# A change to a kernel

A Trainium2 kernel in raw Bass. Each change is traced through the code before it is run; then its result is given, and at the end why.

## The inputs

From the reference program:

~~~python
D_MODEL = 1024
BATCH = 1
SEQ = 512
DEPTH = 1
CHUNK = 64
GROUP_W = 512
N_GROUPS = 3
D_MIX = N_GROUPS * GROUP_W
H_A = 4
DH_A = GROUP_W // H_A
CONV_K = 4
POOL_WINDOWS = (2, 4, 8, 16)
N_POOL = len(POOL_WINDOWS)
DC_B = GROUP_W // N_POOL
H_C = 4
DH_C = GROUP_W // H_C
N_MEM = 256
EPS = 1e-6
_SIZES = (2 * GROUP_W, GROUP_W, GROUP_W, GROUP_W, 2 * H_A, GROUP_W, GROUP_W, GROUP_W, GROUP_W)
N_IN = sum(_SIZES)
_OFFS = tuple(int(v) for v in np.cumsum(_SIZES)[:-1])
SG_CHUNK = 128
SG_WIDTH = D_MODEL
SG_GROUPS = 8
SG_GROUP_DIM = SG_WIDTH // SG_GROUPS
GLA_HEADS = 4
GLA_KEY_DIM = D_MODEL // 2
GLA_VAL_DIM = D_MODEL
GLA_HEAD_K = GLA_KEY_DIM // GLA_HEADS
GLA_HEAD_V = GLA_VAL_DIM // GLA_HEADS
GLA_GATE_RANK = 16
GLA_GATE_TEMP = 16.0
GLA_CHUNK = 64
D_FF = 4 * D_MODEL
LN_EPS = 1e-5
DEEPNORM_ALPHA = (2.0 * DEPTH) ** 0.25
DEEPNORM_BETA = (8.0 * DEPTH) ** -0.25
D_IN = sum(SPLITS)
SPLIT_POINTS = [int(s) for s in np.cumsum(SPLITS)[:-1]]
def setup_inputs(seed=0):
    out = dict(first_inputs(seed))
    for name, value in second_inputs(seed + 1).items():
        if name != "x":
            out[name + "_2"] = value
    return out
def setup_inputs(seed=0):
    import zlib
    import numpy as np
    out = dict(_drawn_inputs(seed))
    spreads = {}
    factors = {'conv_b': 8.0,
     'mem_norm_g': 8.0,
     'b_in_2': 6.169,
     'sg_ln_g_2': 53.465,
     'sg_ln_b_2': 200.0,
     'sg_b_s_2': 6.223,
     'gla_w_gate2_2': 3.219,
     'gla_b_gate_2': 7.963,
     'gla_norm_g_2': 6.806,
     'ln1_b_2': 2.818,
     'ln2_b_2': 2.738,
     'pool_scale': 2.736,
     'mlstm_norm_g': 2.744}
    for name, (base, spread) in spreads.items():
        noise = np.random.default_rng([zlib.crc32(name.encode()), seed]).standard_normal(out[name].shape)
        drawn = base * np.exp(spread * noise) if base else spread * noise
        out[name] = __import__('jax').numpy.asarray(drawn.astype(out[name].dtype))
    for name, factor in factors.items():
        out[name] = (out[name] * factor).astype(out[name].dtype)
    return out
~~~

## The kernel

This version passes the check below. Parts that the changes do not touch are left out, as marked.

~~~python
import numpy as np
P = 128
S = 512
D = 1024
TT = S // P
KC = D // P
NMEM = 256
MT = NMEM // P
H = 4
GW = 512
RMS_EPS = 1e-6
LN_EPS = 1e-5
# ... lines 13 to 21 left out
DV = 256
# ... lines 23 to 41 left out
def block_list(a):
    w_in, w_kv, w_out = a["w_in"][0], a["w_mem_kv"][0], a["w_out"][0]
    w_in2, w_out2, w_ff1 = a["w_in_2"][0], a["w_out_2"][0], a["w_ff1_2"][0]
    def chunks(w):
        return w.rearrange("(k p) n -> p k n", p=P)
    blocks = []
    def fm(name, w, c0, width):
# ... lines 49 to 78 left out
def two_blocks(nc, a, out, x1_spill, m_spill, s_spill):
# ... lines 80 to 92 left out
    first = {name: of[0] for name, of in steps.items()}
# ... lines 94 to 104 left out
    RAW = [place(f"w_raw{i}", [P, 2048]) for i in range(2)]
    WH = [place(f"w_hi{i}", [P, 2048], f32r) for i in range(2)]
    WL = [place(f"w_lo{i}", [P, 2048], f32r) for i in range(2)]
    XS = top[0]
# ... lines 109 to 114 left out
    IDENT = place("ident", [P, P])
# ... lines 116 to 154 left out
    MEMH = at("mem_t_hi", [P, KC, NMEM], XS, f32r)
    MEML = at("mem_t_lo", [P, KC, NMEM], XS + 8 * K1, f32r)
    MEM = at("mem", [P, MT, D], A + 32 * K1)
    MEMT = at("mem_t", [P, KC, NMEM], A + 40 * K1)
# ... lines 159 to 190 left out
    XN = at("x_normed", [P, TT, D], A + 16 * K1)
# ... lines 192 to 197 left out
    KM = at("k_mem", [P, H, NMEM], A + 72 * K1 + 64)
    VM = at("v_mem", [P, MT, GW], A + 76 * K1 + 64)
    KML = at("k_mem_lo", [P, H, NMEM], A + 72 * K1 + 64, f32r)
    VML = at("v_mem_lo", [P, MT, GW], A + 76 * K1 + 64, f32r)
    KMH = at("k_mem_hi", [P, H, NMEM], A + 80 * K1 + 64, f32r)
# ... lines 203 to 207 left out
    VM_RAW = at("w_raw_vm0", [P, 2048], A + 64 * K1 + 64)
# ... lines 209 to 214 left out
    PROB = [at(f"probs{i}", [P, H, NMEM], A + 56 * K1 + 4 * K1 * i) for i in range(2)]
    UP = at("u_padded", [P, 4, PAD + S], A + 40 * K1)
# ... lines 217 to 233 left out
    R = at("r_silu", [P, KC, S], A + 56 * K1)
# ... lines 235 to 261 left out
    MH = [WH[0], at("w_hi3", [P, 2048], XS, f32r), WH[1]]
    ML_ = [WL[0], at("w_lo3", [P, 2048], XS + 8 * K1, f32r), WL[1]]
    MRAW = [at("w_raw2", [P, 2048], TURNED), RAW[0], RAW[1], at("w_raw3", [P, 2048], TURNED + 8 * K1)]
# ... lines 265 to 268 left out
    ML_ += [at(f"w_lo{i}", [P, 2048], A + o * K1, f32r) for i, o in ((4, 32), (5, 64))]
# ... lines 270 to 277 left out
    with ctx:
        bank = [ctx.enter_context(nc.psum_tensor(f"bank{b}", [P, 512], f32)) for b in range(8)]
        def sem(name):
            return ctx.enter_context(nc.semaphore(name))
        w_loaded = [sem(f"w_loaded{i}") for i in range(2)]
        w_hi, w_lo, w_used = sem("w_hi_done"), sem("w_lo_done"), sem("w_block_used")
        w0_loaded, w1_loaded = [sem(f"w_block0_quarter{i}_loaded") for i in range(2)], sem("w_block1_first_half_loaded")
        w_half_hi = sem("w_block1_to_4_first_half_hi")
        w0_hi, w0_lo = sem("w_block0_first_quarter_and_second_half_hi"), sem("w_block0_to_4_early_parts_lo")
# ... lines 287 to 300 left out
        ident_in, columns_in, tables_in, thin_in, fg_wg2_in = (
# ... lines 302 to 306 left out
        poolw_in, bv_in, ws_in, sg_in, vm0_loaded, ln_in = (sem(s + "_in") for s in
# ... lines 308 to 311 left out
        memt_in, mem_lo = [sem(f"mem_t_in{i}") for i in range(3)], sem("mem_t_lo")
        mem_diagonals, vm_scaled, ws_masked = (sem(s) for s in ("mem_diagonals", "vm_scaled", "w_s_masked"))
        x_normed, t_hi = (sem(s) for s in ("x_normed", "turned_hi"))
# ... lines 315 to 344 left out
            b, u = turn[key]
            eng.wait_ge(bank_free[b], u + 1)
        def quarters(t):
            return t.rearrange("p (a b) -> p a b", a=4)
        def slot_of(n):
            return 2 if n - 1 in PAIRED else OTHER_SLOT.get(n, n % 2)
        def weights(n, pair):
# ... lines 352 to 358 stand in the diff
        HI_0, LO_0 = len(blocks), len(blocks) - 1
        assert ff1_0 % 2 == 0
        WO, WO2 = first["w_out"], first["w_out2"]
        WO_SUMS = (M5, M3, M6, M7, M4)
        WO_LEFT = (M1, M2, M5, "m0", "m1", M3, M6, M7, M4)
        WO_LEFT_SLOT = (0, 1, 2, 3, 0, 1, 2, 1, 2)
        WO_SLOT = {M5: 0, M3: 1, M6: 0, M7: 1, M4: 0}
        GATES = first["q"]
        TURN_X = {3: (0, 1, 2, 3), 4: (4, 5, 6, 7)}
        ML = first["z_a"]
        AT = ML + 4
        Q = first["q2"]
        LOW = Q
        LV = first["a_v"]
        GO = LV + 2 * LEVELS
        SG = first["a_u"] + 4
# ... lines 375 to 418 left out
        def vo_slot(i):
# ... lines 420 to 422 left out
            return WH[s], WL[s]
# ... lines 424 to 446 left out
        def vo_key(i, t):
            return ("vo", i // 7, VO_FIRST.get(i % 7, i % 7), t)
# ... lines 449 to 451 left out
        def up_raw_tile(k, n):
            return RAW[n][:, 1024 * k:1024 * (k + 1)].rearrange("p (c f) -> p c f", c=4)
# ... lines 454 to 463 left out
        def ff1_bank(q, i):
            return bank[(2 if q % 2 == 0 else 5) + {P2: 1, P5: 2, P3: 2}.get(i, 0)]
# ... lines 466 to 474 left out
        def fm_key(name, c):
            return ("fm", steps[name][c // 2], c % 2)
        @block.tensor
        def _(pe):
            n_used = [0]
            def take(b, key):
                turn[key] = (b, uses[b])
                if uses[b]:
                    pe.wait_ge(bank_free[b], uses[b])
                uses[b] += 1
                return bank[b]
            def give(ins, key):
                ins.then_inc(bank_full[turn[key][0]], 1)
            def three(dst, lh, ll, rh, rl, start, stop, onto=False):
                pe.matmul(dst, lh, rh, start=start, stop=False, skip_group_check=onto)
                pe.matmul(dst, lh, rl, start=False, stop=False, skip_group_check=onto)
                return pe.matmul(dst, ll, rh, start=False, stop=stop, skip_group_check=onto)
            def fm_block(n, xh, xl, between=None, chunk_ready=None):
                wh, wlo = weights(n, (WH, WL))
                pe.wait_ge(w_lo, n + 1)
                for t in range(wh.shape[2] // P):
                    key = ("fm", n, t)
                    dst = take(t, key)[:, :]
                    for k in range(KC):
                        if chunk_ready and t == 0:
                            chunk_ready(k)
                        last = three(dst, wh[:, k, tile_of(t)], wlo[:, k, tile_of(t)], xh[:, k, :], xl[:, k, :],
                                     k == 0, k == KC - 1)
                    give(last, key)
# ... lines 504 to 507 left out
            def vo_product(i, between=None):
                wh, wl = (four_chunks(t) for t in vo_slot(i))
# ... lines 510 to 519 left out
                for t in range(2):
                    key, b = vo_key(i, t), VO_BANK[m] + t
                    if m in VO_FIRST or m == M4:
                        take(b, key)
                    for kk in range(4):
# ... lines 525 to 527 left out
                        last = three(bank[b][:, :], lh[:, kk, tile_of(t)], ll[:, kk, tile_of(t)], wh[:, kk, :], wl[:, kk, :],
# ... lines 529 to 531 left out
                    else:
                        give(last, key)
# ... lines 534 to 540 left out
            def fm_block_by_halves(n, name, done, turns):
                wh, wlo = weights(n, (WH, WL))
                pe.wait_ge(w_lo, n + 1)
                for half in range(2):
                    c = slice(half * S // 2, (half + 1) * S // 2)
                    for t in range(2):
                        key = ("fm", n, t)
                        if half == 0:
                            take(t, key)
                        for k in range(KC):
# ... lines 551 to 553 left out
                            last = three(bank[t][:, c], wh[:, k, tile_of(t)], wlo[:, k, tile_of(t)], TH[:, k, c], TL[:, k, c],
# ... lines 555 to 557 left out
                        if half:
                            give(last, key)
# ... lines 560 to 565 left out
            def tm_block(n, g, groups, lhs, tiles=TT, between=None):
                wh, wlo = weights(n, (WH, WL))
                by_halves = blocks[n][1] == "vm"
                if not by_halves:
                    pe.wait_ge(w_lo, n + 1)
                for j in range(tiles):
                    key = ("tm", n - g, j)
                    if g == 0:
                        take(2 + j, key)
                    for kk in range(4):
                        if by_halves and j == 0 and kk == 0: pe.wait_ge(w0_lo, n + 2)
                        if by_halves and j == 0 and kk == 2: pe.wait_ge(w_lo, n + 1)
                        xh, xl = lhs(kk)
                        last = three(bank[2 + j][:, :], xh[:, tile_of(j)], xl[:, tile_of(j)], wh[:, kk, :], wlo[:, kk, :],
# ... lines 580 to 582 left out
                    if g == groups - 1:
                        give(last, key)
# ... lines 585 to 593 left out
            def tm_pair(n, groups, e, own, turn_one=None, turns=None):
                w = [weights(n - 1 + b, (WH, WL)) for b in range(2)]
                x = [staged(0), staged(own)]
                n0 = n + 1 - groups
                for b, j in ((0, 0), (0, 1), (1, 0), (1, 1), (0, 2), (1, 2), (0, 3), (1, 3)):
                    g, key = groups - 2 + b, ("tm", n0, j)
                    if j == 0:
                        pe.wait_ge(w_lo, n + b)
                        pe.wait_ge(x_lo, e + b + 1)
                    if g == 0:
                        take(2 + j, key)
# ... lines 605 to 608 left out
                    if b:
                        give(last, key)
                    elif j == TT - 1:
# ... lines 612 to 623 left out
            def turn_four(src, b, key):
                dst = take(b, key)
                for i in range(4):
                    last = pe.transpose(dst[:, tile_of(i)], src(i), IDENT[:, :])
                give(last, key)
# ... lines 629 to 632 left out
            def mem_rows():
                pe.wait_ge(mem_diagonals, MT)
                dst = take(7, "mem_rows")
                for j in range(MT):
                    last = pe.matmul(dst[:, tile_of(j)], ONES[:, :], MROWS[:, j, :], start=True, stop=True)
                give(last, "mem_rows")
# ... lines 639 to 645 stand in the diff
                        take(b, key)
                    for k in range(k0, k1):
                        pe.wait_ge(mem_lo, k + 1)
                        last = three(bank[b][:, 0:NMEM], wh[:, k, tile_of(t)], wlo[:, k, tile_of(t)], MEMH[:, k, :], MEML[:, k, :],
                                     k == 0, k == KC - 1)
                    if k1 == KC:
# ... lines 652 to 657 stand in the diff
                    pe.wait_ge(x_normed, TT)
                    turn_four(lambda j: XN[:, j, tile_of(c)], 4 + c % 4, ("xT", c))
            def thin(i, key, c=slice(0, S)):
                pe.wait_ge(thin_lo, i + 1)
                w = THIN_W[i][:, :, :, :].rearrange("p k i c -> p k (i c)")
                if c.start == 0:
                    take(2 if i == 0 else 7, key)
# ... lines 665 to 668 left out
                if c.stop == S:
                    give(last, key)
            def gates():
                drained(pe, "thin_gates")
                dst = take(6, "gates")
                for j in range(TT):
                    last = pe.transpose(dst[:, 2 * THIN * j:2 * THIN * (j + 1)], GATES_T[:, tile_of(j)],
                                        IDENT[0:2 * THIN, 0:2 * THIN])
                give(last, "gates")
            def sum_f():
# ... lines 679 to 681 left out
                dst = take(6, "F")
# ... lines 683 to 686 left out
                give(last, "F")
            def g_rows():
                pe.wait_ge(g_done, 1)
                dst = take(1, "g_rows")
                for j in range(TT):
                    last = pe.transpose(dst[0:H, tile_of(j)], GG[:, j, :], IDENT[:, :])
                give(last, "g_rows")
            def m_columns():
                pe.wait_ge(m_done, 1)
                dst = take(0, "m_columns")
                for j in range(TT):
                    last = pe.transpose(dst[:, H * j:H * j + H], MROW[:, tile_of(j)], IDENT[0:H, 0:H])
                give(last, "m_columns")
            def mlstm_scores(h):
                pe.wait_ge(qk_done, 8 + h + 1)
                for i, b, c0, t0 in ((0, 2, 0, 0), (1, 3, 0, P), (2, 4, 0, 2 * P), (3, 4, 256, 2 * P)):
                    key, q = ("ms", h, b), h % 2
                    if i != 3:
                        take(b, key)
                    last = three(bank[b][:, c0:c0 + S - t0], MLKH[q][:, 1, tile_of(i)], MLKL[:, 4 + h, tile_of(i)],
                                 MLKH[q][:, 0, t0:S], MLKL[:, h, t0:S], True, True)
                    if i != 2:
                        give(last, key)
            def mlstm_sums(h):
# ... lines 711 to 717 left out
                for j in range(TT):
                    key, c = ("num", h, j // 2), j % 2 * (P + 1)
                    if j % 2 == 0:
                        dst = take(5 + j // 2, key)
# ... lines 722 to 724 left out
                    if j % 2:
                        give(last, key)
# ... lines 727 to 729 left out
            def mem_scores(j):
# ... lines 731 to 734 left out
                for i in range(2):
                    dst = take(2 + i, ("cs", j, i))
                    for h in (2 * i, 2 * i + 1):
                        q = (h % 2) * NMEM
                        last = three(dst[:, q:q + NMEM], QCH[:, h, tile_of(j)], QCL[:, h, tile_of(j)], KMH[:, h, :], KML[:, h, :],
                                     True, True)
                    give(last, ("cs", j, i))
# ... lines 742 to 745 left out
            def mem_values(pair):
# ... lines 747 to 750 left out
                for i in range(2):
                    dst = take(6 + i, ("yc", pair, i))
# ... lines 753 to 757 left out
                    give(last, ("yc", pair, i))
            def pool_mix():
                for g in range(4):
                    pe.wait_ge(pooled, POOLED_LO[g])
                    dst = take(2 + g, ("pool", g))
                    give(three(dst[:, :], POOLWH[:, g, :], POOLWL[:, g, :], UPD[:, g, :], UPDL[:, g, PAD:PAD + S], True, True), ("pool", g))
            def gate_logits():
                drained(pe, "thin_low")
                pe.wait_ge(gate2_lo, 1)
                for h in range(H):
                    dst = take(4 + h, ("lg", h))
                    give(pe.matmul(dst[:, :], WG2S[:, tile_of(h)], ALT[:, :], start=True, stop=True), ("lg", h))
            def gla_diagonal(h):
                pe.wait_ge(lv_qk, 2 + 5 * h)
                dst = take(h % 2, ("lv", -1, h))
                pe.matmul(dst[:, :], ONESR[:, :], QKPH[:, :], start=True, stop=False)
                give(pe.matmul(dst[:, :], ONESR[:, :], QKPL[:, :], start=False, stop=True), ("lv", -1, h))
            def gla_pairs(level, half):
                pe.wait_ge(lv_qk, level_count(level))
                if level == LEVELS - 1:
                    pe.wait_ge(lv_qk, LAST_LEVEL + 5 + half)
                    dst = take(6 + half, ("lv", level, half))
                    pe.matmul(dst[:, :], ONESR[:, :], QKLH[:, half * S:half * S + S], start=True, stop=False)
                    give(pe.matmul(dst[:, :], ONESR[:, :], QKLL[:, half * S:half * S + S], start=False, stop=True), ("lv", level, half))
                    return
                dst = take(6 + half, ("lv", level, half))
# ... lines 784 to 786 left out
                give(last, ("lv", level, half))
# ... lines 788 to 791 left out
            def gla_out(j):
# ... lines 793 to 800 left out
                for i in range(2):
                    dst = take(2 + i, ("o2", j, i))
# ... lines 803 to 808 left out
                    give(last, ("o2", j, i))
                if j < TT - 1:
                    for i in range(2):
                        dst = take(4 + i, ("kv", j, i))
# ... lines 813 to 815 left out
                        give(last, ("kv", j, i))
# ... lines 817 to 821 left out
            def sg_mix(i):
# ... lines 823 to 825 left out
                for g in (2 * i, 2 * i + 1):
                    dst = take(2 + g % 2, ("sg", g))
                    for j in range(TT):
                        last = pe.matmul(dst[:, tile_of(j)], VH[:, j, tile_of(g)], WST[:, g, :], start=True, stop=True)
                    give(last, ("sg", g))
# ... lines 831 to 834 left out
            def wo_product(x, w, b0, begin=False, onto=None, part=False, end=False, between=None):
                wh, wl = (four_chunks(t) for t in w)
                pe.wait_ge(x_lo, x + 1)
                lh, ll = wo_left(x)
                for t in range(2):
                    key = ("wo", b0, t)
                    if begin:
                        take(b0 + t, key)
                    if onto:
                        pe.wait_ge(onto[0], onto[1] + t)
                    for kk in range(4):
                        last = three(bank[b0 + t][:, :], lh[:, kk, tile_of(t)], ll[:, kk, tile_of(t)], wh[:, kk, :], wl[:, kk, :],
                                     begin and kk == 0, kk == 3, not begin)
                    if part: last.then_inc(vo_first, 1)
                    if end: give(last, key)
# ... lines 850 to 858 left out
            def w_out_products():
                block_w = {n: (WH[slot_of(n)], WL[slot_of(n)]) for n in range(WO, WO + 4)}
                sum_w = {i: (WH[s], WL[s]) for i, s in WO_SLOT.items()}
                pe.wait_ge(w_lo, WO + 1)
                wo_product(0, block_w[WO], 2, begin=True, part=True)
                wo_done[M1] = (vo_first, 8)
                pe.wait_ge(w_lo, WO + 2)
                wo_done[M2] = wo_product(1, block_w[WO + 1], 2, onto=(vo_copied, 7))
                pe.wait_ge(w_lo, WO + 3)
# ... lines 868 to 877 left out
                pe.wait_ge(w_lo, WO + 4)
                wo_product(3, block_w[WO + 3], 4, end=True)
                pe.wait_ge(vo_lo, wo_count(M7))
                wo_product(7, sum_w[M7], 6, onto=(vo_added, 7), part=True)
                wo_done[M7] = (vo_first, 14)
                wo_product(4, block_w[WO + 3], 6, onto=(vo_added, 9), end=True, between=lambda: turn_row("x1T", x1_done, 0))
                turn_row("x1T", x1_done, 1)
# ... lines 885 to 891 stand in the diff
                if n in (AT + 3, AT + 5): mem_values((n - AT - 3) // 2)
                if 0 <= n - AT < TT: mem_scores(n - AT)
                if 0 <= n - AT - 1 < TT: probs_turn(n - AT - 1)
                if n == WO - 1: pool_mix()
                if 0 < n - LV < 4:
                    gla_pairs(level_of(n), 0)
                    gla_pairs(level_of(n), 1)
# ... lines 899 to 904 left out
            for n in range(ff1_0):
# ... lines 906 to 909 left out
                    pass
                elif n == WO:
                    w_out_products()
                elif n == WO2 + 3:
                    tm_pair(n, 2, E_WO2 + 2, 3, lambda j: turn_row("h1T", h1_done, j), {(0, 2): 0, (0, 3): 1})
                elif n == Q:
                    fm_block_by_halves(n, "x1T", x1_done, {(0, 7): 2, (1, 3): 3})
# ... lines 917 to 923 stand in the diff
                elif name == "vm":
                    tm_block(n, i, 2, resident(MEMH, MEML, i), MT, between=(lambda: side(n)) if n in MID else None)
                elif name == "w_out2":
                    pe.wait_ge(x_lo, i + 1 + E_WO2)
                    tm_block(n, i % 2, 2, staged(i % 2))
                elif blocks[n][0] == "tm":
                    tm_block(n, i % 2, 2, resident(TH, TL, i % 2), between=(lambda: gla_diagonal(n - LV)) if LV <= n < LV + H else None)
                elif n == GATES:
                    fm_block(n, TH, TL, lambda: thin(0, "thin_gates"), lambda k: drained(pe, ("xT", k)))
                else:
                    fm_block(n, TH, TL, between=(lambda: side(n)) if n in MID else None)
                for m in VO_AFTER.get(n, ()):
# ... lines 936 to 939 left out
                    vo_product(m, {M1: gates, V1: gate_logits}.get(m))
# ... lines 941 to 947 left out
            def ff1_pair_by_halves(turns):
                pair = weights(ff1_0, (WH, WL)), tuple(t[:, :].rearrange("p (k c) -> p k c", k=KC) for t in (W2H, W2L))
                for half in range(2):
                    c = slice(half * S // 2, (half + 1) * S // 2)
                    for b, (wh, wlo) in enumerate(pair):
                        if half == 0 and b == 0: pe.wait_ge(own_lo, 1)
                        if half == 0 and b == 1: pe.wait_ge(w2_lo, 1)
                        for t in range(2):
                            key = ("fm", ff1_0 + b, t)
                            if half == 0:
                                take(2 * b + t, key)
                            for k in range(KC):
# ... lines 960 to 962 left out
                                last = three(bank[2 * b + t][:, c], wh[:, k, tile_of(t)], wlo[:, k, tile_of(t)], TH[:, k, c], TL[:, k, c],
# ... lines 964 to 966 left out
                            if half:
                                give(last, key)
# ... lines 969 to 1001 left out
            def product_tile(p, t):
                i, s = divmod(p, QUADS)
                key, slot = ("ff2", i, t), split_slot(p)
                wh, wl = four_chunks(MH[slot]), four_chunks(ML_[slot])
# ... lines 1006 to 1011 left out
                dst = take(M_BANK[i] + t, key) if s == 0 else bank[M_BANK[i] + t]
                for kk in range(4):
                    last = three(dst[:, :], MXH[slot][:, kk, tile_of(t)], MXL[slot][:, kk, tile_of(t)], wh[:, kk, :], wl[:, kk, :],
                                 s == 0 and kk == 0 and i not in (M3, M7), s == QUADS - 1 and kk == 3, i in (M3, M7))
                if s == QUADS - 1:
                    give(last, key)
                return last
            def product_ready(p):
                pe.wait_ge(w_lo, LO_0 + p + 1)
# ... lines 1021 to 1035 left out
                    product_tile(p, t)
        @block.scalar
        def _(act):
            links = [0]
            def link(ins):
                links[0] += 1
                ins.then_inc(act_chain, 1)
                act.wait_ge(act_chain, links[0])
            def split(n, loads=0, more=0):
                w = blocks[n][2].shape[1] * blocks[n][2].shape[2]
                act.wait_ge(*((vm0_loaded, 16) if n == first["vm"] else (w_loaded[n % 2], loads + 16 * (n // 2 + 1 - (n % 2 == 0 and n > 2)))))
                if n >= 2 and slot_of(n) != 2:
                    s, v = slot_before.get(n, block_done.get(n - 2))
                    act.wait_ge(s, more + v)
                c0 = w // 2 if n in (1, 2, 3, GATES) else 0
                if c0 and n != 1:
                    act.activation(WH[n % 2][:, 0:c0], raw_of(n)[:, 0:c0], ACT.Copy).then_inc(w_half_hi, 1)
                act.activation(WH[slot_of(n)][:, c0:w], raw_of(n)[:, c0:w], ACT.Copy).then_inc(w_hi, 1)
            def vo_split(i):
                raw, loaded, count = vo_raw_of(i)
                act.wait_ge(loaded, count)
# ... lines 1057 to 1071 left out
            def silus(n):
                name, i = name_of(n)
                c0 = 4 if name == "k" else 0
                for t in range(2):
                    drained(act, ("fm", n, t))
# ... lines 1077 to 1108 left out
            def split_x(slot, src):
                act.activation(XH[slot][:, :], src, ACT.Copy).then_inc(x_hi, 1)
            def load_constants():
                act.dma_start(VC[:, :], a["vector_columns"]).then_inc(columns_in, 16)
                act.dma_start(IDENT[:, :], a["c_ident"]).then_inc(ident_in, 16)
            def mean_squares(dst, src, c, before=0):
                if before:
                    act.wait_ge(squared, before)
                act.activation(dst, src, ACT.Square, scale=1 / 32, accum_out=SSQ[:, c:c + 1]).then_inc(squared, 1)
# ... lines 1118 to 1122 left out
            def mem_values_scaled():
                for j in range(MT):
                    drained(act, ("tm", first["vm"], j))
# ... lines 1126 to 1138 left out
            def softmax_exp(j):
                act.wait_ge(max_done, j + 1)
                for h in range(H):
                    b = full(act, ("cs", j, h // 2))
                    ins = act.activation(PROB[j % 2][:, h, :], b[:, (h % 2) * NMEM:(h % 2 + 1) * NMEM], ACT.Exp,
# ... lines 1144 to 1188 left out
            def x_chunks_hi(n):
                for c in TURN_X[n]:
                    b = full(act, ("xT", c))
                    act.activation(TH[:, c, :], b[:, :], ACT.Copy, scale=col(C_NORM + c)).then_inc(t_hi, 1)
            def side(n):
                if n in (1, 2):
                    for j in (2 * n - 2, 2 * n - 1):
                        act.wait_ge(x_in[j], 16)
                        mean_squares(XN[:, j, :], RES[:, j, :], MT + j)
                if n in (2, first["u"]):
# ... lines 1199 to 1230 left out
                if n == first["u"] + 1: pooled_hi(0)
                if n == first["z_b"]: pooled_hi(2)
# ... lines 1233 to 1279 left out
            def drain(n):
                name, i = name_of(n)
                fm = [(("fm", n, t), 2 * i + t) for t in range(2)]
# ... lines 1283 to 1354 left out
            def stage(n):
# ... lines 1356 to 1358 left out
                if name == "w_out2":
                    act.wait_ge(m_ready, 4 if i == 0 else 8)
                    g, src = i % 2, R
# ... lines 1362 to 1371 left out
            def wo_split(i, before):
# ... lines 1373 to 1375 left out
                act.activation(WH[WO_SLOT[i]][:, :], raw[:, :], ACT.Copy).then_inc(vo_hi, 1)
# ... lines 1377 to 1422 left out
            def mem_chunks_hi(c0, c1, s):
                act.wait_ge(memt_in[s], 16)
                for c in range(c0, c1):
                    act.activation(MEMH[:, c, :], MEMT[:, c, :], ACT.Copy, scale=col(C_MEMN + c)).then_inc(t_hi, 1)
            act.wait_ge(w0_loaded[0], 16)
            act.activation(WH[0][:, 0:512], RAW[0][:, 0:512], ACT.Copy).then_inc(w0_hi, 1)
# ... lines 1429 to 1431 left out
            act.activation(WH[0][:, 512:1024], RAW[0][:, 512:1024], ACT.Copy).then_inc(w_hi, 1)
            mem_chunks_hi(2, 4, 1)
            act.wait_ge(w1_loaded, 16)
            act.activation(WH[1][:, 0:1024], RAW[1][:, 0:1024], ACT.Copy).then_inc(w_half_hi, 1)
            act.wait_ge(w_loaded[0], 16)
            act.activation(WH[0][:, 1024:], RAW[0][:, 1024:], ACT.Copy).then_inc(w0_hi, 1)
# ... lines 1438 to 1459 left out
            def left_sum_hi(dst, src, need):
                act.wait_ge(left_sum, need)
                act.activation(dst, src, ACT.Copy).then_inc(left_hi_done, 1)
# ... lines 1463 to 1554 left out
        def _(dve):
# ... lines 1556 to 1562 left out
            def split(n, more=0):
# ... lines 1564 to 1567 left out
                if c0 and n != 1:
                    dve.wait_ge(w_half_hi, n)
                    ins = lower(WL[n % 2][:, 0:c0], raw_of(n)[:, 0:c0], WH[n % 2][:, 0:c0])
                    ins.then_inc(w0_lo, 1)
                dve.wait_ge(w_hi, more + (n + 1))
                if n - 2 in PAIRED:
                    dve.wait_ge(own_lo, 1 + PAIRED.index(n - 2))
                    lower(WL[slot_of(n)][:, 0:w], RAW[n % 2][:, 0:w], WH[slot_of(n)][:, 0:w]).then_inc(w_lo, 2)
                    return
                lower(WL[slot_of(n)][:, c0:w], raw_of(n)[:, c0:w], WH[slot_of(n)][:, c0:w]).then_inc(w_lo, 1)
# ... lines 1578 to 1607 left out
            def x_t_raw(u, m):
                c = slice(256 * m, 256 * m + 256)
                if u == 0:
                    for k in range(KC):
                        drained(dve, ("xT", k))
# ... lines 1613 to 1622 left out
            def vo_fold(i):
                u, m = divmod(i, 7)
                for t in range(2):
# ... lines 1626 to 1638 left out
                    if m in (M3, M7):
                        ins = dve.tensor_tensor(o, o, b[:, :], ALU.add)
                    if m in (M7, M4):
                        ins = dve.tensor_tensor(v, v, as_v(b[:, :]), ALU.subtract if m == M7 else ALU.add)
# ... lines 1643 to 1691 left out
            def split_x(slot, e, src, more=0):
                dve.wait_ge(x_hi, more + (e + 1))
                lower(XL[slot][:, :], src, XH[slot][:, :]).then_inc(x_lo, 1)
# ... lines 1695 to 1724 left out
            def conv_taps(c, key):
                dve.wait_ge(conv_first, c + 1)
                b = full(dve, key)
                for back in (1, 2, 3):
                    ins = dve.scalar_tensor_tensor(QK[:, c, back:S], b[:, 0:S - back], col(C_CW + 8 * (3 - back) + c),
# ... lines 1730 to 1736 left out
            def mlstm_weights(h):
# ... lines 1738 to 1745 left out
                for i in range(TT):
                    c = slice(ML_OFF[i], ML_OFF[i] + P)
                    ins = dve.tensor_tensor(p[:, c], p[:, c], TRIU[:, :], ALU.mult)
                link(ins)
                for i, b, c0 in ((0, 2, 0), (1, 3, 0), (2, 4, 0), (3, 4, 384)):
# ... lines 1751 to 1753 left out
                    ins = dve.scalar_tensor_tensor(p[:, c], bank[b][:, c0:c0 + w], SCALE, p[:, c], ALU.mult, ALU.mult)
                    if i != 2:
                        free(ins, ("ms", h, b))
            def mlstm_out(h):
# ... lines 1758 to 1765 left out
                for i in range(2):
                    ins = dve.tensor_tensor(RDEN[:, 2 * i:2 * i + 2], sums[i][:, :, P], RDEN[:, 2 * i:2 * i + 2], ALU.max)
# ... lines 1768 to 1804 left out
            def softmax(j):
# ... lines 1806 to 1815 left out
                dve.tensor_tensor(PROB[j % 2][:, :, :], PROB[j % 2][:, :, :],
                                  SSUM[:, :].unsqueeze(2).to_broadcast([P, H, NMEM]), ALU.mult).then_inc(probs_done, 1)
# ... lines 1818 to 1825 left out
            def pool_window(g):
                drained(dve, fm_key("u", g))
                dve.wait_ge(pooled, POOLED[g - 1] if g else 1)
                src, w = UP[:, g, :], 1
                while w < WINDOWS[g]:
                    dst = PW[w.bit_length() % 2][:, :]
                    link(dve.tensor_tensor(dst[:, PAD:], src[:, PAD:], src[:, PAD - w:PAD + S - w], ALU.add))
                    src, w = dst, 2 * w
# ... lines 1834 to 1968 left out
            def gla_norm(j):
# ... lines 1970 to 1976 left out
                if j < TT - 1:
                    dve.wait_ge(etot_done, 1)
                    for h in range(H):
                        b = full(dve, ("kv", j, h // 2))
                        src = b[:, (h % 2) * DV:(h % 2 + 1) * DV]
                        if j == 0:
                            ins = dve.tensor_copy(STATE[:, h, :], src)
                        else:
                            ins = dve.scalar_tensor_tensor(STATE[:, h, :], STATE[:, h, :], ETOT[:, h * TT + j:h * TT + j + 1],
# ... lines 1986 to 1988 left out
            def gla_y(j, i):
                b = full(dve, ("oT", j, i))
                if GO + 1 + j > first["g_b"]:
                    drained(dve, ("fm", GO + j, 1))
                for cc in range(4):
# ... lines 1994 to 1997 left out
                    ins = dve.scalar_tensor_tensor(r, b[:, tile_of(cc)], col(C_GN + c), r, ALU.mult, ALU.mult)
# ... lines 1999 to 2042 left out
            def side(n):
                if n in (1, 2):
                    for j in (2 * n - 2, 2 * n - 1):
                        dve.wait_ge(rstd_done, j + 1)
                        dve.tensor_scalar(XN[:, j, :], RES[:, j, :], RST[:, MT + j:MT + j + 1], None, ALU.mult).then_inc(x_normed, 1)
# ... lines 2048 to 2067 left out
                if n == GATES + 1:
                    dve.wait_ge(ident_in, 16)
                    for j in range(MT):
                        dve.wait_ge(rstd_done, TT + j + 1)
                        dve.tensor_scalar(MROWS[:, j, :], IDENT[:, :], RST[:, j:j + 1], None, ALU.mult).then_inc(mem_diagonals, 1)
# ... lines 2073 to 2152 left out
            def h1_rows_lo(j):
                for half in range(2):
                    c = slice(4 * half, 4 * half + 4)
                    dve.wait_ge(h1_hi, 2 * j + half + 1)
                    if j == TT - 1:
                        src = quarters(bank[6 + half][:, :])
                    else:
                        drained(dve, ("h1T", j, half))
                        src = H1T[:, c, tile_of(j)]
                    lower(TL[:, c, tile_of(j)], src, TH[:, c, tile_of(j)]).then_inc(h1_lo, 1)
# ... lines 2163 to 2201 left out
            def drain(n):
                name, i = name_of(n)
                fm = [(("fm", n, t), 2 * i + t) for t in range(2)]
# ... lines 2205 to 2273 left out
            def wo_split(i):
                dve.wait_ge(vo_hi, wo_count(i))
                lower(WL[WO_SLOT[i]][:, :], wo_raw_of(i)[0][:, :], WH[WO_SLOT[i]][:, :]).then_inc(vo_lo, 1)
            def x1_rows(m, n, t):
                return RES[:, 2 * m + t, 512 * n:512 * n + 512]
            def wo_sum(i):
                a11, a12, a21, a22 = (Y[:, k:k + 4, 256 * m:256 * m + 256] for m in range(2) for k in (0, 8))
                if i == M5: ins = dve.tensor_tensor(a21, a21, a22, ALU.subtract)
                if i == M6:
                    dve.wait_ge(vo_sum, 5)
                    ins = dve.tensor_tensor(a11, a11, a21, ALU.subtract)
                if i == M3:
                    dve.wait_ge(vo_sum, 6)
                    ins = dve.tensor_tensor(a12, a12, a11, ALU.subtract)
                if i == M7:
                    dve.wait_ge(vo_sum, 6)
                    ins = dve.tensor_tensor(a21, a22, a11, ALU.subtract)
                ins.then_inc(vo_sum, 1)
            def wo_first_fold(t):
                dve.wait_ge(vo_copied, 6 + t + 1)
                for m, n, op in ((1, 0, ALU.add), (0, 1, ALU.subtract), (1, 1, ALU.subtract)):
                    r = x1_rows(m, n, t)
                    ins = dve.tensor_tensor(r, r, YP[t][:, :], op)
# ... lines 2297 to 2359 left out
            def mem_chunks_lo(c0, c1):
                for c in range(c0, c1):
                    dve.wait_ge(t_hi, c + 1)
                    dve.scalar_tensor_tensor(MEML[:, c, :], MEMT[:, c, :], col(C_MEMN + c),
                                             MEMH[:, c, :].bitcast(f32), ALU.mult, ALU.subtract).then_inc(mem_lo, 1)
            dve.wait_ge(columns_in, 16)
            dve.wait_ge(w0_hi, 1)
            lower(WL[0][:, 0:512], RAW[0][:, 0:512], WH[0][:, 0:512]).then_inc(w0_lo, 1)
            mem_chunks_lo(0, 2)
            dve.wait_ge(w_hi, 1)
            lower(WL[0][:, 512:1024], RAW[0][:, 512:1024], WH[0][:, 512:1024]).then_inc(w_lo, 1)
            mem_chunks_lo(2, 4)
            dve.wait_ge(w_half_hi, 1)
            lower(WL[1][:, 0:1024], RAW[1][:, 0:1024], WH[1][:, 0:1024]).then_inc(w0_lo, 1)
            dve.wait_ge(w0_hi, 2)
            lower(WL[0][:, 1024:], RAW[0][:, 1024:], WH[0][:, 1024:]).then_inc(w0_lo, 1)
# ... lines 2376 to 2393 left out
            def squares(m):
                for t in range(2):
                    drained(dve, ("fm", ff1_0 + m, t))
# ... lines 2397 to 2410 left out
            def left_sum_lo(dst, src, hi, n):
                dve.wait_ge(left_hi_done, n)
                lower(dst, src, hi).then_inc(left_lo_done, 1)
# ... lines 2414 to 2431 left out
            def right_lo(p):
                dve.wait_ge(w_hi, HI_0 + p + 1)
                lower(ML_[split_slot(p)][:, :], MRAW[p % QUADS][:, :], MH[split_slot(p)][:, :]).then_inc(w_lo, 1)
# ... lines 2435 to 2439 left out
            def fold(i, t, *quadrants):
                key = ("ff2", i, t)
                b = full(dve, key)
                for m, n, op in quadrants:
                    ins = dve.tensor_tensor(rows(m, n, t), rows(m, n, t), b[:, :], op)
                free(ins, key)
                drained(dve, key)
            def fold_one(t):
                key = ("ff2", M1, t)
                b = full(dve, key)
                for m, n, op in ((0, 0, ALU.add), (0, 1, ALU.subtract), (1, 0, ALU.add), (1, 1, ALU.subtract)):
                    ins = dve.scalar_tensor_tensor(rows(m, n, t), rows(m, n, t), ALPHA, b[:, :], ALU.mult, op)
# ... lines 2452 to 2531 left out
        def _(pool):
# ... lines 2533 to 2537 left out
            def rstd(dst, src, w, mean, eps):
# ... lines 2539 to 2541 left out
                link(pool.tensor_scalar(RTMP[:, 0:w], src, mean, eps, ALU.mult, ALU.add))
                pool.tensor_tensor(dst, RTMP[:, 0:w], NHALF[:, 0:w], ALU.pow).then_inc(rstd_done, 1)
            def split_own(n):
                pool.wait_ge(w_hi, n + 1)
                pool.tensor_tensor(WL[2][:, :], RAW[n % 2][:, :], WH[2][:, :].bitcast(f32), ALU.subtract).then_inc(own_lo, 1)
            def load_all(dst, src, s):
                pool.dma_start(dst, src.partition_broadcast(P)).then_inc(s, 16)
# ... lines 2549 to 2603 left out
            for j in range(TT):
                drained(pool, ("tm", first["a_v"] + 2, j))
# ... lines 2606 to 2628 left out
            def add_block(i, s, k, n):
                pool.wait_ge(w_lo, LO_0 + QUADS * i + s + 1)
# ... lines 2631 to 2634 left out
            for s in range(1, QUADS): add_block(M1, s, 0, 1)
            for s in range(QUADS): add_block(M5, s, 1, 1)
            for s in range(QUADS): add_block(M6, s, 1, 0)
            for s in range(QUADS): add_block(M3, s, 0, 1)
            pool.wait_ge(hidden_sums, 3 * QUADS)
            load_all(L2G[:, :], a["ln2_g_2"][0], ln_in)
            load_all(L2B[:, :], a["ln2_b_2"][0], ln_in)
# ... lines 2642 to 2651 stand in the diff
            def load_mem_t(k0, k1, s):
                c = slice(k0, k1)
                sp.dma_start(MEMT[:, c, :], a["mem_t"].rearrange("(k p) m -> p k m", p=P)[:, c, :]).then_inc(memt_in[s], 16)
            def load_x(j):
                sp.dma_start(RES[:, j, :], a["x"][0, j * P:j * P + P, :]).then_inc(x_in[j], 16)
            load_part(0, 0, 2, w0_loaded[0])
            load_mem_t(0, 2, 0)
# ... lines 2659 to 2661 left out
            load_part(0, 4, 8, w_loaded[0])
            load_mem_t(4, 8, 2)
            load_part(1, 4, 8, w_loaded[1])
            sp.dma_start(four_chunks(VM_RAW), blocks[2][2]).then_inc(vm0_loaded, 16)
# ... lines 2666 to 2714 left out
            for q in range(1, PAIRS):
                if q == 1:
                    sp.wait_ge(w_lo, LO_0)
# ... lines 2718 to 2738 left out
            for s in range(QUADS):
                sp.wait_ge(w_lo, LO_0 + QUADS * M4 + s + 1)
                load_quad(s, 1, 1)
            for s in range(QUADS):
                sp.wait_ge(w_lo, LO_0 + QUADS * M7 + s + 1)
# ... lines 2744 to 2791 left out
~~~

## The check

Each version is built for the chip and then run in the instruction-level simulator with its race detector on. The run must end, and the outputs must be finite and agree with the reference within bounds. A version can fail by a data race, a semaphore race, a deadlock, NaN or inf, wrong values, a read of memory that it has not written, or a refusal by the build. The simulator fills memory that was never written with NaN and refuses most reads of bytes that still belong to an earlier tile.

## Change 1, to the kernel above

~~~diff
--- before.py
+++ after.py
@@ -352,7 +352,7 @@
             k, c = blocks[n][2].shape[1:]
             return tuple(t[slot_of(n)][:, 0:k * c].rearrange("p (k c) -> p k c", c=c) for t in pair)
         def raw_of(n):
-            return VM_RAW if n == first["vm"] else RAW[n % 2]
+            return VM_RAW if n == first["vm"] else RAW[1 - n % 2 if n in (3, 4) else n % 2]
         def tile_of(j):
             return slice(j * P, j * P + P)
         ff1_0 = first["ff1"]
@@ -639,7 +639,7 @@
             def km_part(n, k0, k1):
                 wh, wlo = weights(n, (WH, WL))
                 if n == 0: pe.wait_ge(*{0: (w0_lo, 1), 2: (w_lo, 1), 4: (w0_lo, 3)}[k0])
-                if n == 1: pe.wait_ge(*{0: (w0_lo, 2), 4: (w_lo, 2)}[k0])
+                if n == 1: pe.wait_ge(w_lo, 2)
                 for t in range(2):
                     key, b = ("fm", n, t), 2 - 2 * n + t
                     if k0 == 0:
@@ -652,6 +652,27 @@
                         give(last, key)
                 b, u = turn[key]
                 block_done[n] = (bank_full[b], u + 1)
+            def km_high_first(n, k0, k1):
+                wh, wlo = weights(n, (WH, WL))
+                dst = [take(2 - 2 * n + t, ("fm", n, t))[:, 0:NMEM] for t in range(2)]
+                pe.wait_ge(mem_lo, k1)
+                pe.wait_ge(w_half_hi, 1)
+                for t in range(2):
+                    for k in range(k0, k1):
+                        pe.matmul(dst[t], wh[:, k, tile_of(t)], MEMH[:, k, :], start=k == 0, stop=False)
+                        pe.matmul(dst[t], wh[:, k, tile_of(t)], MEML[:, k, :], start=False, stop=False)
+                pe.wait_ge(w0_lo, 2)
+                for t in range(2):
+                    for k in range(k0, k1):
+                        pe.matmul(dst[t], wlo[:, k, tile_of(t)], MEMH[:, k, :], start=False, stop=False, skip_group_check=True)
+            def turn_x_by_rows(chunks):
+                pe.wait_ge(ident_in, 16)
+                dst = [take(4 + c % 4, ("xT", c)) for c in chunks]
+                for j in range(TT):
+                    pe.wait_ge(x_normed, j + 1)
+                    for b, c in zip(dst, chunks):
+                        last = pe.transpose(b[:, tile_of(j)], XN[:, j, tile_of(c)], IDENT[:, :])
+                        if j == TT - 1: give(last, ("xT", c))
             def turn_x(chunks):
                 pe.wait_ge(ident_in, 16)
                 for c in chunks:
@@ -885,7 +906,7 @@
                 pe.wait_ge(vo_lo, wo_count(M4))
                 wo_done[M4] = wo_product(8, sum_w[M4], 0, end=True)
             def side(n):
-                turn_x(TURN_X.get(n, ()))
+                (turn_x_by_rows if n == 3 else turn_x)(TURN_X.get(n, ()))
                 if 0 <= n - ML < H: mlstm_scores(n - ML)
                 if 0 <= n - ML - 1 < H: mlstm_sums(n - ML - 1)
                 if 0 <= n - ML - 2 < H: mlstm_turn(n - ML - 2)
@@ -917,7 +938,7 @@
                 elif n == 0:
                     km_part(0, 0, 2)
                     km_part(0, 2, 4)
-                    km_part(1, 0, 4)
+                    km_high_first(1, 0, 4)
                     km_part(0, 4, 8)
                 elif n == 1:
                     km_part(1, 4, 8)
@@ -2642,10 +2663,12 @@
         @block.sync
         def _(sp):
             def load(n, src, more=0):
-                if n >= 2:
-                    sp.wait_ge(w_lo, more + (n - 1))
+                if n == 3:
+                    sp.wait_ge(w0_lo, 3)
+                elif n >= 2:
+                    sp.wait_ge(w_lo, more + {4: 2, 5: 5}.get(n, n - 1))
                 k, c = blocks[n][2].shape[1:]
-                sp.dma_start(RAW[n % 2][:, 0:k * c].rearrange("p (k c) -> p k c", c=c), src).then_inc(w_loaded[n % 2], 16)
+                sp.dma_start(raw_of(n)[:, 0:k * c].rearrange("p (k c) -> p k c", c=c), src).then_inc(w_loaded[n % 2], 16)
             def load_part(n, k0, k1, s):
                 c = slice(k0, k1)
                 sp.dma_start(RAW[n][:, :].rearrange("p (k c) -> p k c", k=KC)[:, c, :], blocks[n][2][:, c, :]).then_inc(s, 16)
~~~

### Trace

1. The hunks in order.
   - `raw_of`: blocks 3 and 4 swap raw buffers, 3 to `RAW[0]` and 4 to `RAW[1]`.
   - `km_part`: block 1 now always waits `w_lo` 2.
   - New `km_high_first`: banks 0 and 1; semaphores `mem_lo`, `w_half_hi`, `w0_lo`; reads `WH[1]`, `WL[1]`, `MEMH`, `MEML`.
   - New `turn_x_by_rows`: banks 4 to 7, `x_normed`, `ident_in`.
   - `side`: uses the new turn for n = 3.
   - Block 0's branch of the tensor queue: `km_high_first(1, 0, 4)` replaces `km_part(1, 0, 4)`.
   - `load`: block 3 waits `w0_lo` 3, block 4 `w_lo` 2, block 5 `w_lo` 5; the destination is `raw_of(n)`; the semaphore stays `w_loaded[n % 2]`.

2. Buffers of the swapped blocks. Does block 3 overwrite block 0's raw data too early? Vector increments `w0_lo` at `WL[0][:, 0:512]` (1), `WL[1][:, 0:1024]` (2) and `WL[0][:, 1024:]` (3). The third is the last vector read of `RAW[0]`. It follows `dve.wait_ge(w0_hi, 2)`, which scalar's last read of `RAW[0]` posts. The `512:1024` piece comes earlier on both engines. Block 3 enters a free buffer.

3. Block 4 goes to `RAW[1]` after `w_lo` 2. `w_lo` 1 is the `WL[0][:, 512:1024]` piece and 2 is block 1's second half in `split(1)`. Block 1's first half was lowered before that, so `RAW[1]` is free. Block 5 also uses `RAW[1]` and waits `w_lo` 5, which is block 4 lowered (`n + 1` = 5). Block 6 uses `RAW[0]` and waits `w_lo` 5, while block 3 was lowered at 4. The splits on scalar and vector both read `raw_of(n)`. The bytes are ordered.

4. Load counts. In `split`, `w_loaded[n % 2]` is awaited at `16 * (n // 2 + 1 - (n % 2 == 0 and n > 2))`: block 1 at 16, block 3 at 32, block 4 at 32, block 5 at 48. `w_loaded[1]` receives 16 from `load_part(1, 4, 8, w_loaded[1])` and 16 from `load(3)`, so the totals fit. Can the wait for 16 be met by the wrong DMA?

5. Formerly `load(3)` waited `w_lo` 2. That count comes from vector's `split(1)`, behind `w_hi` 2, which scalar's `split(1)` posts only after its wait `w_loaded[1]` >= 16. So the second DMA on `w_loaded[1]` could not start until the first had been awaited.

6. Now `load(3)` waits `w0_lo` 3. Its chain backwards: vector's `lower(WL[0][:, 1024:], ...)` needs `w0_hi` 2. Scalar posts that after `act.wait_ge(w_loaded[0], 16)`, which is the other semaphore. Scalar's earlier printed waits are `w0_loaded[0]`, `memt_in[1]` (through `mem_chunks_hi(2, 4, 1)`) and `w1_loaded`. Vector's printed waits before it are `columns_in`, `w0_hi`, `t_hi`, `w_hi` 1 and `w_half_hi` 1. None is `w_loaded[1]`; `w1_loaded` is a different semaphore, for the first half of block 1.

7. Does queue order on SP close it? SP issues `load_part(0, 4, 8)`, `load_mem_t(4, 8, 2)`, `load_part(1, 4, 8, w_loaded[1])`, then the `VM_RAW` load, and later `load(3)`. The Trainium skill (DMA: Bandwidth & Descriptors) says that completion is not FIFO per issuing engine. It also says that two DMAs in flight on one semaphore can meet a wait for the first before it has fully landed. So landing of `load_part(0, 4, 8)` proves nothing about `load_part(1, 4, 8)`, and `load(3)` may add to `w_loaded[1]` while that part is still in flight. Scalar's `w_loaded[1]` >= 16 for block 1 can then be met by a mixture, and `RAW[1][:, 1024:2048]` can be read early. This is a semaphore race.

8. The omitted lines 2666 to 2714 hold the call of `load(3)`. An SP wait there that implied block 1's second half had landed would order the two DMAs, but no printed line does. Omitted lines 1429 to 1431 on scalar precede the `512:1024` activation; the printed flow there needs the first memory chunks and the second quarter of block 0, not `w_loaded[1]`. The other loads: `load(4)` on `w_loaded[0]` is behind `w_lo` 2, itself behind scalar's wait for 16; `load(5)` is behind block 3's wait for 32; `load(6)` is behind block 4's wait for 32. Only block 3 is exposed.

9. `km_high_first(1, 0, 4)`. `weights(1)` gives `wh` as [P, 8, 256], so k = 0 to 3 are columns 0 to 1023, the half that `w_half_hi` 1 covers. `mem_lo` 4 means `MEML` chunks 0 to 3 are written, and each follows its `MEMH` chunk through `t_hi`. `wlo` chunks 0 to 3 are ready at `w0_lo` 2. `take(2 - 2 * n + t)` gives banks 0 and 1, the same that `km_part(1, 4, 8)` computes. Is the accumulation right? `start` is true only at k = 0 for the first matmul in each bank, the rest add, and the last comes from `km_part(1, 4, 8)` with `stop` at k = 7. All three products of every k are present, so the sum is unchanged apart from order. `block_done[1]` is still set by `km_part(1, 4, 8)`.

10. `km_part(1, 4, 8)` waits `w_lo` 2, as its removed table had for k0 = 4; the removed entry for k0 = 0 has no caller left. Waiting for `w_lo` 2 does not depend on that PE step, since block 1's split has no slot wait for n < 2. No cycle appears.

11. `turn_x_by_rows((0, 1, 2, 3))`. It takes banks 4, 5, 6, 7, one per chunk. For j = 0, 1, 2, 3 it waits `x_normed` 1, 2, 3, 4, and vector posts one per row in `side(1)` and `side(2)`. Each bank gets four transposes on disjoint columns and is given at j = 3, after which scalar's `x_chunks_hi(3)` reads it. All four takes come first, but none of these banks is released by this same call, so no wait closes on itself. The fp32 transposes into 128-column slices are those of `turn_four`, reordered.

12. Ranking. The buffer swap, the new accumulation and the row-wise turn close. The open fault is `load(3)` incrementing `w_loaded[1]` with nothing printed ordering it after the wait for `load_part(1, 4, 8, w_loaded[1])`. The data may well arrive in time, but a detector of semaphore races should refuse the wait for 16 that two DMAs can meet. The forecast is a semaphore race, with the unseen SP lines as the main doubt.

Verdict before the run: it fails with a semaphore race (chance of passing: 21 in 100).

### Result

The version failed with a semaphore race.

~~~text
SemaphoreRace: Activation (I-6564) waits for semaphore $101 w_loaded1 >= 16, which can be met by SP (I-10086) (incremented it to 16) and also by SP (I-10091) (incremented it to 32): on hardware the wait may pass after either.
~~~

## Trying a fix

Step 7 found this: SP (I-10086), reaching 16, is `load_part(1, 4, 8, w_loaded[1])`, and SP (I-10091), reaching 32, is `load(3)`. The repair can order that load after the awaited 16; SP's own wait on `w_loaded[1]` does so and keeps the early `w0_lo` gate.

~~~diff
--- before.py
+++ after.py
@@ -2666,4 +2666,5 @@
                 if n == 3:
                     sp.wait_ge(w0_lo, 3)
+                    sp.wait_ge(w_loaded[1], 16)
                 elif n >= 2:
                     sp.wait_ge(w_lo, more + {4: 2, 5: 5}.get(n, n - 1))
~~~

SP issues block 3's DMA only after the 16 increments of block 1's second half, so scalar's wait for 16 counts that part alone. The new wait is fed by a DMA already issued, so it closes no cycle. Later loads on the semaphore stay behind block 3's wait for 32. The remaining risk is a second fault this race hid, in left-out users of `RAW` or in the four banks taken together; it looks small. Chance of passing: 86 in 100.

The patched version passed the check.

The run confirms that one wait on SP removes the race and closes no cycle; the patched version was not run on a chip. The patch cures the fault: block 3's DMA starts after block 1's second half has landed. It gives up the overlap of those two DMAs, but keeps the buffer swap and the high-first products.

## Why change 1 failed

The rule is that of the Trainium skill (DMA: Bandwidth & Descriptors): two DMAs in flight on one semaphore can let a wait pass before the first has landed. On a chip `split(1)` could so read `RAW[1]` stale (not run). Before the change `load(3)` waited `w_lo` 2, which vector's `split(1)` posts only after scalar has passed its wait for 16. The new gate, `w0_lo` 3, implies neither that wait nor the landing of the part it counts.

The trace in hindsight. The forecast was right. Steps 5 to 7 decided it, and they hold. The load counts of step 4 hold too.

Steps 8 and 12 left open an unseen SP wait; the message settles that none orders the pair, and the patched version supplies one.

To carry over. When a load is released by another event, as here with its move to another buffer, check that the new release still implies the earlier wait on the DMA semaphore it increments; otherwise let the issuing queue wait for the earlier DMA's full count first, or move the semaphore with the buffer, in the load and in its wait.
